# A change to a kernel

A Trainium2 kernel in Tile. Each change is traced through the code before it is run; then its result is given, and at the end why.

## The inputs

From the reference program:

~~~python
D_MODEL = 2048
BATCH = 1
SEQ = 256
DEPTH = 1
HEAD_DIM = 128
N_HEADS_DIFF = 6
N_HEADS_MOBA = 4
N_HEADS_DIL = 6
N_SELF_HEADS = N_HEADS_DIFF + N_HEADS_MOBA + N_HEADS_DIL
W_DIFF = N_HEADS_DIFF * HEAD_DIM
W_MOBA = N_HEADS_MOBA * HEAD_DIM
W_DIL = N_HEADS_DIL * HEAD_DIM
MIX_WIDTH = W_DIFF + W_MOBA + W_DIL
DIFF_QK_DIM = HEAD_DIM // 2
Q_BLOCK = 128
MOBA_BLOCK = 256
MOBA_TOPK = 3
MOBA_Q_CHUNK = 64
DIL_PAIRS = ((128, 1), (512, 4), (2048, 16))
DIL_BLOCK = 128
N_BUCKETS = 32
REL_MAX_DIST = 2048
N_MEM = 256
N_MEM_HEADS = 4
MEM_WIDTH = N_MEM_HEADS * HEAD_DIM
D_FF = 5632
CONV_WIDTH = 3
NORM_EPS = 1e-6
NEG_INF = -1e30
kernel_name = 'hybrid_diff_moba_dilated_trunk'
_drawn_inputs = setup_inputs
def setup_inputs(seed: int = 0) -> dict:
    key = jax.random.key(seed)
    ks = jax.random.split(key, 19)
    f32 = jnp.float32
    def w(k, shape, fan_in):
        return jax.random.normal(k, shape, f32) * fan_in ** -0.5
    def gain(k, shape):
        return 1.0 + 0.02 * jax.random.normal(k, shape, f32)
    return {
        'x': jax.random.normal(ks[0], (BATCH, SEQ, D_MODEL), f32),
        'mem': jax.random.normal(ks[1], (BATCH, N_MEM, D_MODEL), f32),
        'w_in': w(ks[2], (DEPTH, D_MODEL, 3 * MIX_WIDTH), D_MODEL),
        'w_out': w(ks[3], (DEPTH, MIX_WIDTH, D_MODEL), MIX_WIDTH),
        'g_mix': gain(ks[4], (DEPTH, D_MODEL)),
        'diff_lambda': 0.1 * jax.random.normal(ks[5], (DEPTH, 4, DIFF_QK_DIM), f32),
        'diff_subln': gain(ks[6], (DEPTH, HEAD_DIM)),
        'rel_bias_table': 0.3 * jax.random.normal(ks[7], (N_BUCKETS, N_SELF_HEADS), f32),
        'g_cross': gain(ks[8], (DEPTH, D_MODEL)),
        'g_mem': gain(ks[9], (DEPTH, D_MODEL)),
        'w_cq': w(ks[10], (DEPTH, D_MODEL, MEM_WIDTH), D_MODEL),
        'w_ckv': w(ks[11], (DEPTH, D_MODEL, 2 * MEM_WIDTH), D_MODEL),
        'w_co': w(ks[12], (DEPTH, MEM_WIDTH, D_MODEL), MEM_WIDTH),
        'g_ffn': gain(ks[13], (DEPTH, D_MODEL)),
        'w_up': w(ks[14], (DEPTH, D_MODEL, 2 * D_FF), D_MODEL),
        'conv_w': w(ks[15], (DEPTH, CONV_WIDTH, D_FF), CONV_WIDTH),
        'conv_b': 0.01 * jax.random.normal(ks[16], (DEPTH, D_FF), f32),
        'w_down': w(ks[17], (DEPTH, D_FF, D_MODEL), D_FF),
        'g_final': gain(ks[18], (D_MODEL,)),
    }
def setup_inputs(seed=0):
    import zlib
    import numpy as np
    out = dict(_drawn_inputs(seed))
    spreads = {}
    factors = {'g_mix': 3.32,
     'diff_subln': 5.417,
     'g_cross': 8.0,
     'g_mem': 8.0,
     'g_ffn': 4.043,
     'conv_b': 28.277,
     'g_final': 8.083}
    for name, (base, spread) in spreads.items():
        noise = np.random.default_rng([zlib.crc32(name.encode()), seed]).standard_normal(out[name].shape)
        drawn = base * np.exp(spread * noise) if base else spread * noise
        out[name] = __import__('jax').numpy.asarray(drawn.astype(out[name].dtype))
    for name, factor in factors.items():
        out[name] = (out[name] * factor).astype(out[name].dtype)
    return out
~~~

## The kernel

This version passes the check below.

~~~python
import math
from contextlib import ExitStack
import numpy as np
import concourse.bass as bass
import concourse.tile as tile
from concourse import mybir
from concourse.masks import make_identity
from concourse._compat import with_exitstack
F32 = mybir.dt.float32
F32R = mybir.dt.float32r
AF = mybir.ActivationFunctionType
ALU = mybir.AluOpType
AX = mybir.AxisListType
P = 128
D = 2048
S = 256
NT = 2
KD = D // P
HA, HB, HC = 6, 4, 6
NH = HA + HB + HC
DFF = 5632
KF = DFF // P
CW = 3
NMH = 4
MW = NMH * P
NBUCK = 32
EPS = 1e-6
NEG = -1.0e30
LAM_INIT = 0.8 - 0.6 * math.exp(-0.3 * 0)
HALF = 1024
NRAW = 4
NSPLIT = 5
LEAD = 4
NACC = 5
MIX, MEM, CROSS, FFN = range(4)
GCOLS = 128
BUCKET_AT = list(range(17)) + [22, 30, 40, 54, 73, 99, 134, 182, 246]
RL = 384
def bias_constants():
    dist = 255 - np.arange(RL)
    bucket = np.searchsorted(np.array(BUCKET_AT), np.maximum(dist, 0), side="right") - 1
    onehot = np.zeros((NBUCK, RL), np.float32)
    onehot[bucket, np.arange(RL)] = dist >= 0
    add = np.full((NH, RL), NEG, np.float32)
    add[: HA + HB, dist >= 0] = 0.0
    times = (dist <= 128).astype(int) + (dist % 4 == 0) + (dist % 16 == 0)
    seen = (dist >= 0) & (times > 0)
    add[HA + HB :, seen] = np.log(times[seen].astype(np.float64)).astype(np.float32)
    return onehot, add
@with_exitstack
def trunk(ctx, tc, x, mem, w_in, w_out, diff_lambda, rel_bias_table, w_cq, w_ckv, w_co, w_up, conv, w_down,
          g_final, onehot, biasadd, out):
    nc = tc.nc
    PE, DVE, ACT, POOL, SP = nc.tensor, nc.vector, nc.scalar, nc.gpsimd, nc.sync
    PSUM = bass.MemoryType.PSUM
    cst = ctx.enter_context(tc.tile_pool(name="cst", bufs=1))
    wpool = ctx.enter_context(tc.tile_pool(name="wpool", bufs=1))
    tmp = ctx.enter_context(tc.tile_pool(name="tmp", bufs=1))
    buf0 = ctx.enter_context(tc.tile_pool(name="buf0", bufs=1))
    psum = ctx.enter_context(tc.tile_pool(name="psum", bufs=1, space=PSUM))
    dram = ctx.enter_context(tc.tile_pool(name="dram", bufs=1, space=bass.MemoryType.DRAM))
    att_ctx = ExitStack()
    buf1 = att_ctx.enter_context(tc.tile_pool(name="buf1", bufs=1))
    head_ctx = ExitStack()
    pools = {"att": head_ctx.enter_context(tc.tile_pool(name="heads", bufs=1))}
    ctx.enter_context(tc.manual_schedule())
    def acc_tile():
        return psum.tile([P, 512], F32, tag="acc", name="acc", bufs=NACC)
    def at_tile():
        return psum.tile([P, 512], F32, tag="at", name="at", bufs=8 - NACC)
    turn = [0]
    def any_tile():
        turn[0] += 1
        return (acc_tile if turn[0] % 8 < NACC else at_tile)()
    def small(n, name, bufs=4):
        return tmp.tile([P, n], F32, tag=f"sm_{name}", name=name, bufs=bufs)
    class Piece:
        def __init__(self, srcs, mm, extra=None, shift=0):
            self.srcs, self.mm, self.extra, self.shift = srcs, mm, extra, shift
            self.raw = None
            self.parts = [None, None]
    pieces = []
    def wsrc(w, row0, nk, col0, ncol):
        pitch = w.shape[-1]
        return bass.AP(tensor=w.tensor, offset=w.offset + row0 * pitch + col0,
                       ap=[[pitch, P], [P * pitch, nk], [1, ncol]])
    def new_raw(p):
        if p.raw is None:
            p.raw = wpool.tile([P, 2 * HALF], F32, tag="raw", name="raw", bufs=NRAW)
    def load(p):
        new_raw(p)
        at = 0
        for src in p.srcs:
            n = 1
            for _, c in src.ap[1:]:
                n *= c
            dst = p.raw[:, at:at + n]
            if len(src.ap) == 3:
                dst = dst.rearrange("p (k n) -> p k n", k=src.ap[1][1])
            SP.dma_start(dst, src)
            at += n
        assert at == 2 * HALF
    def load_half(p, h):
        new_raw(p)
        src = p.srcs[0]
        k = src.ap[1][1] // 2
        half = bass.AP(tensor=src.tensor, offset=src.offset + h * k * src.ap[1][0],
                       ap=[list(src.ap[0]), [src.ap[1][0], k], list(src.ap[2])])
        SP.dma_start(p.raw[:, h * HALF:(h + 1) * HALF].rearrange("p (k n) -> p k n", k=k), half)
    def part_tiles(p):
        return [wpool.tile([P, HALF + 256], F32R, tag=t, name=t, bufs=NSPLIT)[:, p.shift:p.shift + HALF] for t in ("hi", "lo")]
    def split_hi(p, h):
        hi, lo = part_tiles(p)
        ACT.copy(hi, p.raw[:, h * HALF:(h + 1) * HALF])
        p.parts[h] = (hi, lo)
        if p.extra is not None and h == 0:
            p.extra[0]()
    def split_lo(p, h):
        hi, lo = p.parts[h]
        DVE.tensor_tensor(lo, p.raw[:, h * HALF:(h + 1) * HALF], hi.bitcast(F32), op=ALU.subtract)
        if p.extra is not None and h == 0:
            p.extra[1]()
    pre, post = {}, {}
    def before(i, f):
        pre.setdefault(i, []).append(f)
    def after(i, f):
        post.setdefault(i, []).append(f)
    def now():
        return 2 * len(pieces)
    cur = [0]
    xin = cst.tile([P, GCOLS + KD * S], F32, name="xin")
    gT = xin[:, :4 * KD + 1]
    subg = gT[:, 4 * KD:]
    xT = xin[:, GCOLS:].rearrange("p (k n) -> p k n", k=KD)
    mhalf = cst.tile([P, 1], F32, name="mhalf")
    POOL.memset(mhalf, -0.5)
    ones = cst.tile([P, 1], F32, name="ones")
    POOL.memset(ones, 1.0)
    ident = cst.tile([P, P], F32, name="ident")
    make_identity(nc, ident)
    def rstd_of(ss, n, width, r=None):
        ms = small(width, f"ms{width}")
        DVE.tensor_scalar(ms, ss, 1.0 / n, EPS, op0=ALU.mult, op1=ALU.add)
        if r is None:
            r = small(width, f"rstd{width}")
        POOL.tensor_tensor(r, ms, mhalf.to_broadcast([P, width]) if width > 1 else mhalf, op=ALU.pow)
        return r
    def high(src, g, dst, k):
        ACT.activation(dst()[:, k, :S], src, AF.Copy, scale=gT[:, g * KD + k:g * KD + k + 1])
    def low(src, g, dst, k):
        DVE.scalar_tensor_tensor(dst()[:, k, S:], src, gT[:, g * KD + k:g * KD + k + 1], dst()[:, k, :S].bitcast(F32),
                                 op0=ALU.mult, op1=ALU.subtract)
    def put(i, src, g, dst, k):
        for j in range(2):
            after(i, lambda j=j: high(src(k + j), g, dst, k + j))
            before(i + 1, lambda j=j: low(src(k + j), g, dst, k + j))
    def xblock(k):
        return xT[:, k, :]
    rcol, rrow = {}, {}
    squares = {}
    def square_part(i, key, c, src):
        st = {}
        def square():
            tag, bufs = ("sq", 1) if c else ("sqsum", 2)
            st["t"] = t = pools["att"].tile([P, NT, 512], F32, tag=tag, name="sq", bufs=bufs).rearrange("p t n -> p (t n)")
            if not c:
                squares[key] = t
            ACT.activation(t, src(), AF.Square)
        after(i, square)
        if c:
            before(i + 1, lambda: DVE.tensor_tensor(squares[key], squares[key], st["t"], op=ALU.add))
    def norm_factors(i, key):
        st = {}
        def fold():
            q = squares[key]
            for n in (2 * S, S):
                DVE.tensor_tensor(q[:, :n], q[:, :n], q[:, n:2 * n], op=ALU.add)
        def total():
            st["s"] = at_tile()
            for t in range(NT):
                PE.matmul(st["s"][:, t:t + 1], squares[key][:, t * P:(t + 1) * P], ones, start=True, stop=True)
        def column():
            rcol[key] = tmp.tile([P, 2], F32, name=f"rcol_{key}")
            rstd_of(st["s"][:, :2], D, 2, rcol[key])
        def turn():
            st["p"] = at_tile()
            for t in range(NT):
                PE.matmul(st["p"][:, t * P:(t + 1) * P], rcol[key][:, t:t + 1].to_broadcast([P, P]), ident,
                          start=True, stop=True)
        def row():
            rrow[key] = tmp.tile([P, S], F32, tag="rrow", name="rrow", bufs=2)
            ACT.copy(rrow[key], st["p"][:, :S])
        before(i, fold)
        after(i, total)
        before(i + 1, column)
        after(i + 2, turn)
        after(i + 3, row)
    def square_sum(src, acc, n=512):
        junk = tmp.tile([P, 512], mybir.dt.bfloat16, tag="junk", name="junk", bufs=1)
        ACT.activation(junk[:, :n], src, AF.Square, accum_out=acc)
    def sources(w, ks, col0, ncol):
        srcs, at = [], 0
        while at < len(ks):
            n = 1
            while at + n < len(ks) and ks[at + n] == ks[at] + n:
                n += 1
            srcs.append(wsrc(w, ks[at] * P, n, col0, ncol))
            at += n
        return srcs
    def wstat_chunk(w, col0, src, evac, korder=tuple(range(KD)), bank=acc_tile, wide=True):
        accs = [None] * 4
        last = len(korder) // 4 - 1
        def mm(pi):
            def f(p, h):
                hi, lo = (a.rearrange("p (k n) -> p k n", k=2) for a in p.parts[h])
                if pi == 0 and h == 0:
                    accs[:] = [bank() for _ in range(4)]
                def high(n, j):
                    i = 4 * pi + 2 * h + j
                    w, x = hi[:, j, n * P:(n + 1) * P], src()[:, korder[i], :]
                    if wide:
                        PE.matmul(accs[n], w, x, start=(i == 0), stop=False)
                    else:
                        PE.matmul(accs[n][:, :S], w, x[:, :S], start=(i == 0), stop=False)
                        PE.matmul(accs[n][:, :S], w, x[:, S:], start=False, stop=False)
                def low(n, j):
                    i = 4 * pi + 2 * h + j
                    PE.matmul(accs[n][:, :S], lo[:, j, n * P:(n + 1) * P], src()[:, korder[i], :S], start=False,
                              stop=(i == len(korder) - 1))
                if cur[0] <= 2:
                    for j, f in (((0, high), (0, low), (1, high), (1, low)) if cur[0] == 0 else
                                 ((0, high), (1, high), (0, low), (1, low))):
                        for n in range(4):
                            f(n, j)
                    return
                for n in range(4):
                    for j in range(2):
                        high(n, j)
                        low(n, j)
                    if pi == last and h == 1:
                        evac(n, accs[n])
            return f
        for pi in range(last + 1):
            pieces.append(Piece(sources(w, korder[4 * pi:4 * pi + 4], col0, 512), mm(pi)))
    def astat_chunk(w, col0, ncol, src, evac, korder):
        accs = [None] * NT
        nk = 2 * HALF // ncol
        nkh = nk // 2
        last = len(korder) // nk - 1
        def mm(pi):
            def f(p, h):
                hi, lo = (a.rearrange("p (k n) -> p k n", k=nkh) for a in p.parts[h])
                for t in range(NT):
                    if pi == 0 and h == 0:
                        accs[t] = acc_tile()
                    o = accs[t][:, :ncol]
                    for j in range(nkh):
                        i = nk * pi + nkh * h + j
                        k = korder[i]
                        xh = src()[:, k, t * P:(t + 1) * P]
                        xl = src()[:, k, S + t * P:S + (t + 1) * P]
                        PE.matmul(o, xh, hi[:, j, :], start=(i == 0), stop=False)
                        PE.matmul(o, xh, lo[:, j, :], start=False, stop=False)
                        PE.matmul(o, xl, hi[:, j, :], start=False, stop=(i == len(korder) - 1))
                    if pi == last and h == 1:
                        evac(t, o)
            return f
        for pi in range(last + 1):
            pieces.append(Piece(sources(w, korder[pi * nk:(pi + 1) * nk], col0, ncol), mm(pi), shift=56))
    def merge(a):
        t = tmp.tile([P, S], F32, tag="mg", name="mg", bufs=4)
        ACT.copy(t, a[:, S:])
        DVE.tensor_tensor(t, a[:, :S], t, op=ALU.add)
        return t
    def turned(a):
        return a.rearrange("p (t n) -> p t n", t=2)[:, :, ::-1]
    def merge_to(n, place, a, scale, key, wait=0, order=lambda a: a):
        m = merge(a)
        before(cur[0] + 1 + wait + n // 2,
               lambda: DVE.scalar_tensor_tensor(place(), order(m), scale, order(rrow[key]), op0=ALU.mult,
                                                op1=ALU.mult))
    def high_low(hi, lo, x, scale=1.0):
        ACT.activation(hi, x, AF.Copy, scale=scale)
        DVE.scalar_tensor_tensor(lo, x, scale, hi.bitcast(F32), op0=ALU.mult, op1=ALU.subtract)
    qT, kT, vN = {}, {}, {}
    hT = {}
    mixed = {}
    cross = {}
    lam = small(1, "lam", 1)
    bias_dram = dram.tile([NH, RL], F32, name="bias_dram")
    BT = {}
    def load_bias(h):
        BT[h] = pools["att"].tile([P, S], F32, tag="bias", name="bias", bufs=4)
        src = bass.AP(tensor=bias_dram.tensor, offset=bias_dram.offset + h * RL, ap=[[1, P], [1, S]])
        SP.dma_start(BT[h], src)
    def store_high(h, dst, o, scale=1.0):
        ACT.activation(dst[:, h, :S], o, AF.Copy, scale=scale)
    def store_low(h, dst, o, scale=1.0):
        DVE.scalar_tensor_tensor(dst[:, h, S:], o, scale, dst[:, h, :S].bitcast(F32), op0=ALU.mult,
                                 op1=ALU.subtract)
    SEG = (slice(0, P), slice(P, 3 * P))
    def products(out, a, b, first=True, last=True):
        for i, (u, w) in enumerate(((0, 0), (0, 1), (1, 0))):
            PE.matmul(out, a[u], b[w], start=first and i == 0, stop=last and i == 2)
    def spare(n):
        return mixed["t"][:, HA + 2 * (n % 2):HA + 2 * (n % 2) + 2, :]
    def parts_high(n, h):
        for j, x in enumerate((qT[h], kT[h])):
            o = P * (1 - j)
            ACT.copy(spare(n)[:, j, o:S], x[:, o:])
    def parts_low(n, h):
        for j, x in enumerate((qT[h], kT[h])):
            o = P * (1 - j)
            DVE.tensor_tensor(spare(n)[:, j, S + o:], x[:, o:], spare(n)[:, j, o:S].bitcast(F32),
                              op=ALU.subtract)
    def scores(n, h, lo=0, hi=P):
        sp = at_tile()
        PE.matmul(sp[:, SEG[0]], qT[h][lo:hi, :P], kT[h][lo:hi, :P], start=True, stop=True)
        w = spare(n)[lo:hi]
        products(sp[:, SEG[1]], [w[:, 0, u * S + P:(u + 1) * S] for u in range(2)],
                 [w[:, 1, u * S:(u + 1) * S] for u in range(2)])
        return sp
    def biased(sp, b, nm):
        s = pools["att"].tile([P, RL], F32, tag="s", name="s", bufs=3)
        m = small(2, "m")
        for t, bt in enumerate((b[:, P:], b)):
            DVE.tensor_tensor_reduce(out=s[:, SEG[t]], in0=sp[:, SEG[t]], in1=bt, scale=1.0, scalar=-3.0e38,
                                     op0=ALU.add, op1=ALU.max, accum_out=m[:, t:t + 1])
        DVE.tensor_scalar_mul(nm, m, -1.0)
        return s
    def exps(s, nm, l):
        for t in range(2):
            ACT.activation(s[:, SEG[t]], s[:, SEG[t]], AF.Exp, bias=nm[:, t:t + 1], accum_out=l[:, t:t + 1])
    def transposed(s):
        pt = at_tile()
        for j in range(3):
            PE.transpose(pt[:, j * P:(j + 1) * P], s[:, j * P:(j + 1) * P], ident)
        return pt
    def copied(pt):
        t = pools["att"].tile([P, RL], F32, tag="pt", name="pt", bufs=4)
        ACT.copy(t.rearrange("p (j n) -> p j n", j=3), pt[:, :3 * P].rearrange("p (j n) -> p j n", j=3)[:, :, ::-1])
        return t
    def set_in(st, key, f):
        st[key] = f()
    def plain_head(i, n, h, v, vcol, ipv=0):
        st = {}
        def softmax():
            st["nm"], st["l"] = small(2, "nm"), small(2, "l2")
            st["s"] = biased(st["sp"], BT[h], st["nm"])
        def normal():
            r = small(2, "r2")
            DVE.reciprocal(r, st["l"])
            for t in range(2):
                DVE.tensor_scalar_mul(st["s"][:, SEG[t]], st["s"][:, SEG[t]], r[:, t:t + 1])
        def pv():
            pt, vv = st["pt"], vN[v]
            st["o"] = o = at_tile()
            c = slice(vcol * P, (vcol + 1) * P)
            PE.matmul(o[:, :S], vv[:, 0, c], pt[:, :S], start=True, stop=False)
            PE.matmul(o[:, P:S], vv[:, 1, c], pt[:, S:3 * P], start=False, stop=True)
        after(i - 1, lambda: parts_high(n, h))
        before(i, lambda: parts_low(n, h))
        after(i, lambda: set_in(st, "sp", lambda: scores(n, h)))
        before(i + 1, softmax)
        after(i + 1, lambda: exps(st["s"], st["nm"], st["l"]))
        before(i + 2, normal)
        after(i + 3, lambda: set_in(st, "tp", lambda: transposed(st["s"])))
        after(i + 4, lambda: set_in(st, "pt", lambda: copied(st["tp"])))
        j = max(i + 5, ipv)
        after(j, pv)
        after(j + 1, lambda: store_high(h, mixed["t"], st["o"][:, :S]))
        before(j + 2, lambda: store_low(h, mixed["t"], st["o"][:, :S]))
    def diff_head(i, n, h, v, vcol):
        st = {}
        def score():
            st["sp"] = [scores(n, h, 64 * c, 64 * c + 64) for c in range(2)]
        def softmax():
            st["nm"], st["l"] = small(4, "nm4"), small(4, "l4")
            st["s"] = [biased(st["sp"][c], BT[h], st["nm"][:, 2 * c:2 * c + 2]) for c in range(2)]
        def exp():
            for c in range(2):
                exps(st["s"][c], st["nm"][:, 2 * c:2 * c + 2], st["l"][:, 2 * c:2 * c + 2])
        def normal():
            r, rl = small(4, "r4"), small(2, "rl")
            DVE.reciprocal(r, st["l"])
            DVE.tensor_scalar_mul(rl, r[:, 2:], lam)
            s0, s1 = st["s"]
            for t in range(2):
                DVE.tensor_scalar_mul(s1[:, SEG[t]], s1[:, SEG[t]], rl[:, t:t + 1])
            for t in range(2):
                DVE.scalar_tensor_tensor(s0[:, SEG[t]], s0[:, SEG[t]], r[:, t:t + 1], s1[:, SEG[t]],
                                         op0=ALU.mult, op1=ALU.subtract)
        def pv():
            pt, vv = st["pt"], vN[v]
            st["o"] = o = at_tile()
            c = slice(vcol * P, (vcol + 1) * P)
            PE.matmul(o[:, :P], pt[:, :P], vv[:, 0, c], start=True, stop=True)
            PE.matmul(o[:, P:S], pt[:, P:S], vv[:, 0, c], start=True, stop=False)
            PE.matmul(o[:, P:S], pt[:, S:3 * P], vv[:, 1, c], start=False, stop=True)
        def square():
            st["ss"] = small(2, "ss2")
            for t in range(2):
                square_sum(st["o"][:, t * P:(t + 1) * P], st["ss"][:, t:t + 1], P)
        def factor():
            st["r"] = rstd_of(st["ss"], P, 2)
        def subnorm():
            st["on"] = pools["att"].tile([P, S], F32, tag="on", name="on", bufs=2)
            for t in range(2):
                DVE.tensor_scalar_mul(st["on"][:, t * P:(t + 1) * P], st["o"][:, t * P:(t + 1) * P],
                                      st["r"][:, t:t + 1])
        def turn():
            st["ot"] = at_tile()
            for t in range(2):
                PE.transpose(st["ot"][:, t * P:(t + 1) * P], st["on"][:, t * P:(t + 1) * P], ident)
        after(i - 1, lambda: parts_high(n, h))
        before(i, lambda: parts_low(n, h))
        after(i, score)
        before(i + 1, softmax)
        after(i + 1, exp)
        before(i + 2, normal)
        after(i + 3, lambda: set_in(st, "tp", lambda: transposed(st["s"][0])))
        after(i + 4, lambda: set_in(st, "pt", lambda: copied(st["tp"])))
        after(i + 5, pv)
        after(i + 6, square)
        before(i + 7, factor)
        before(i + 8, subnorm)
        after(i + 9, turn)
        after(i + 10, lambda: store_high(h, mixed["t"], st["ot"][:, :S], subg))
        before(i + 11, lambda: store_low(h, mixed["t"], st["ot"][:, :S], subg))
    def cross_head(i, h, ipv):
        st = {}
        def score():
            st["sp"] = sp = (acc_tile if h % 2 else at_tile)()
            q, k = qT["x", h], kT["x", h]
            for t in range(2):
                products(sp[:, t * S:(t + 1) * S], [q[:, u, t * P:(t + 1) * P] for u in range(2)],
                         [k[:, u, :] for u in range(2)])
        def maxima():
            m, st["nm"] = small(2, "m"), small(2, "nm")
            DVE.tensor_reduce(m, st["sp"].rearrange("p (t n) -> p t n", t=2), axis=AX.X, op=ALU.max)
            DVE.tensor_scalar_mul(st["nm"], m, -1.0)
        def exp():
            st["s"] = pools["att"].tile([P, 512], F32, tag="s", name="s", bufs=3)
            st["l"] = small(2, "l2")
            for t in range(2):
                sl = slice(t * S, (t + 1) * S)
                ACT.activation(st["s"][:, sl], st["sp"][:, sl], AF.Exp, bias=st["nm"][:, t:t + 1],
                               accum_out=st["l"][:, t:t + 1])
        def normal():
            r = small(2, "r2")
            DVE.reciprocal(r, st["l"])
            for t in range(2):
                sl = slice(t * S, (t + 1) * S)
                DVE.tensor_scalar_mul(st["s"][:, sl], st["s"][:, sl], r[:, t:t + 1])
        def turn():
            st["tp"] = (acc_tile if h % 2 else at_tile)()
            for t in range(2):
                for kb in range(2):
                    PE.transpose(st["tp"][:, (2 * kb + t) * P:(2 * kb + t + 1) * P],
                                 st["s"][:, (2 * t + kb) * P:(2 * t + kb + 1) * P], ident)
        pt = [lambda u=u: cross["t"][:, NMH + 2 * h + u, :] for u in range(2)]
        def low():
            DVE.tensor_tensor(pt[1](), st["tp"], pt[0]().bitcast(F32), op=ALU.subtract)
        def pv():
            vv = [cross["t"][:, 3 * NMH + 2 * u:3 * NMH + 2 * u + 2, h * P:(h + 1) * P] for u in range(2)]
            st["o"] = o = at_tile()
            for kb in range(2):
                products(o[:, :S], [x[:, kb, :] for x in vv], [x()[:, kb * S:(kb + 1) * S] for x in pt],
                         kb == 0, kb == 1)
            high_low(cross["t"][:, h, :S], cross["t"][:, h, S:], o[:, :S])
        after(i, score)
        before(i + 1, maxima)
        after(i + 1, exp)
        before(i + 2, normal)
        after(i + 2, turn)
        after(i + 3, lambda: ACT.copy(pt[0](), st["tp"]))
        before(i + 4, low)
        after(ipv, pv)
    def group(col0, nheads, h0, tag, qscale):
        def put(dst, h, scale):
            def f(n, a):
                dst[h] = t = pools["att"].tile([P, S], F32, tag="qk", name="qk", bufs=16)
                late = 6 if cur[0] < KD // 2 else 0
                if dst is qT:
                    merge_to(n, lambda: t.rearrange("p (t n) -> p t n", t=2), a, scale, "x", late, turned)
                else:
                    merge_to(n, lambda: t, a, scale, "x", late)
            return f
        puts = [put(qT, h0 + i, qscale) for i in range(nheads)] + [put(kT, h0 + i, 1.0) for i in range(nheads)]
        for c in range(2 * nheads // 4):
            wstat_chunk(w_in, col0 + c * 512, lambda: hT["h"], lambda n, a, c=c: puts[4 * c + n](n, a))
        vcol = col0 + 2 * nheads * P
        done = 0
        while done < nheads * P:
            ncol = min(512, nheads * P - done)
            key = (tag, done // 512)
            def evac(t, o, key=key, ncol=ncol):
                if t == 0:
                    vN[key] = pools["att"].tile([P, NT, 512], F32, tag="v", name="v", bufs=2)
                ACT.activation(vN[key][:, t, :ncol], o, AF.Copy, scale=rcol["x"][:, t:t + 1])
            astat_chunk(w_in, vcol + done, ncol, lambda: hT["h"], evac, list(range(KD)))
            done += ncol
    A0, B0, C0 = 0, 3 * HA * P, 3 * (HA + HB) * P
    group(A0, HA, 0, "A", 64 ** -0.5)
    startA = now()
    group(C0, HC, HA + HB, "C", P ** -0.5)
    startC = now()
    group(B0, HB, HA, "B", P ** -0.5)
    startB = now() - 8
    order = []
    for h in range(HA):
        i = startA + (0, 6, 11, 17, 22, 28)[h]
        order.append((i, h))
        diff_head(i, h, h, ("A", h // 4), h % 4)
    for j in range(HC):
        order.append((startC + 3 * j, HA + HB + j))
        plain_head(startC + 3 * j, HA + j, HA + HB + j, ("C", j // 4), j % 4)
    for j in range(HB):
        i = startB + (1, 3, 4, 6)[j]
        order.append((i, HA + j))
        plain_head(i, HA + HC + j, HA + j, ("B", 0), j, startB + 8)
    for i, h in order:
        after(i - 6, lambda h=h: load_bias(h))
    def add_out(c, wide=True):
        def evac(n, a):
            xk = xT[:, 4 * c + n, :]
            if wide:
                DVE.tensor_tensor(xk, a[:, S:], xk, op=ALU.add)
            DVE.tensor_tensor(xk, a[:, :S], xk, op=ALU.add)
        return evac
    def xpart(c):
        return xT[:, 4 * c:4 * c + 4, :].rearrange("p k n -> p (k n)")
    korder = list(range(HA)) + list(range(HA + HB, NH)) + list(range(HA, HA + HB))
    wstat_chunk(w_out, 0, lambda: mixed["t"], add_out(0), korder)
    memdone = now()
    for c in range(1, 4):
        wstat_chunk(w_out, c * 512, lambda: mixed["t"], add_out(c), korder)
    memx = {}
    def load_mem(i):
        memx[i] = pools["att"].tile([P, 4, S], F32, tag="mem", name="memx", bufs=1)
        SP.dma_start(memx[i], mem[:, 4 * i:4 * i + 4, :])
    def new_mem():
        hT["mem"] = buf0.tile([P, KD, 2 * S], F32R, tag="hT", name="hT")
    def open_cross():
        head_ctx.close()
        pools.update(att=att_ctx.enter_context(tc.tile_pool(name="cross", bufs=1)))
    after(memdone - 1, open_cross)
    after(memdone - 1, lambda: load_mem(0))
    before(memdone, new_mem)
    for i in range(4):
        at = memdone + 2 + 6 * i
        for c in range(2):
            put(at + c, lambda k, i=i: memx[i][:, k - 4 * i, :], MEM, lambda: hT["mem"], 4 * i + 2 * c)
        square_part(at + 1, "mem", i, lambda i=i: memx[i].rearrange("p k n -> p (k n)"))
        if i:
            after(at - 3, lambda i=i: load_mem(i))
    startX = now()
    norm_factors(memdone + 23, "mem")
    for c in range(4):
        square_part(memdone + 8 * c, "x1", c, lambda c=c: xpart(c))
    norm_factors(startX + 2, "x1")
    wstat_chunk(w_ckv, 0, lambda: hT["mem"], lambda n, a: put_qk(kT, n, a, 1.0, "mem"))
    def put_qk(dst, n, a, scale, key):
        m = merge(a)
        i = cur[0] + 1 + n // 2
        dst["x", n] = w = pools["att"].tile([P, 2, S], F32R, tag="qk", name="qk", bufs=2 * NMH)
        before(i, lambda: DVE.scalar_tensor_tensor(m, m, scale, rrow[key], op0=ALU.mult, op1=ALU.mult))
        after(i, lambda: ACT.copy(w[:, 0, :], m))
        before(i + 1, lambda: DVE.tensor_tensor(w[:, 1, :], m, w[:, 0, :].bitcast(F32), op=ALU.subtract))
    def new_h1():
        hT["h1"] = buf1.tile([P, KD, 2 * S], F32R, tag="hT", name="hT")
    before(startX, new_h1)
    for i in range(8):
        put(startX + i, xblock, CROSS, lambda: hT["h1"], 2 * i)
    wstat_chunk(w_cq, 0, lambda: hT["h1"], lambda n, a: put_qk(qT, n, a, P ** -0.5, "x1"))
    startV = now()
    def new_cross():
        cross["t"] = buf1.tile([P, KD, 2 * S], F32R, tag="hT", name="hT")
    def evac_v(u):
        def f(t, o):
            hi, lo = (cross["t"][:, 3 * NMH + 2 * w + t, u * S:(u + 1) * S] for w in range(2))
            high_low(hi, lo, o, rcol["mem"][:, t:t + 1])
        return f
    before(startV + 1, new_cross)
    for u in range(2):
        astat_chunk(w_ckv, MW + u * S, S, lambda: hT["mem"], evac_v(u), list(range(KD)))
    for h in range(NMH):
        cross_head(startV + (1, 1, 2, 2)[h], h, startV + (5, 6, 7, 7)[h])
    startO = now()
    for c in range(4):
        wstat_chunk(w_co, c * 512, lambda: cross["t"], add_out(c, False), list(range(NMH)), wide=False)
    startF = now()
    ffn = {}
    def new_h2():
        hT["h2"] = buf0.tile([P, KD, 2 * S], F32R, tag="hT", name="hT")
    before(startO + 1, new_h2)
    for c in range(8):
        put(startO + 2 + c, xblock, FFN, lambda: hT["h2"], 2 * c)
    for c in range(4):
        square_part(startO + 2 * c + 3, "x2", c, lambda c=c: xpart(c))
    def open_ffn():
        att_ctx.close()
        f = ctx.enter_context(tc.tile_pool(name="ffn", bufs=1))
        ffn["p"] = f
        ffn["a"] = f.tile([P, KF, S], F32, name="a")
    after(startF + 6, open_ffn)
    norm_factors(startF + 3, "x2")
    gate = {}
    def evac_g(c, n, a):
        m = merge(a)
        k = 4 * c + n
        def conv():
            DVE.tensor_tensor(m, m, rrow["x2"], op=ALU.mult)
            gate[k] = y = ffn["p"].tile([P, S], F32, tag="y", name="y", bufs=6)
            DVE.tensor_scalar(y, m, convT[:, k, CW - 1:CW], convT[:, k, CW:CW + 1], op0=ALU.mult, op1=ALU.add)
            for j in range(1, CW):
                DVE.scalar_tensor_tensor(y[:, j:], m[:, :S - j], convT[:, k, CW - 1 - j:CW - j], y[:, j:],
                                         op0=ALU.mult, op1=ALU.add)
        before(cur[0] + 1 + n, conv)
        after(cur[0] + 1 + n, lambda: ACT.activation(gate[k], gate[k], AF.Silu))
    def evac_u(c, n, a):
        m = merge(a)
        k = 4 * c + n
        def gated():
            DVE.tensor_tensor(m, m, rrow["x2"], op=ALU.mult)
            DVE.tensor_tensor(ffn["a"][:, k, :], m, gate.pop(k), op=ALU.mult)
        before(cur[0] + 1 + n, gated)
    for c in range(DFF // 512):
        wstat_chunk(w_up, c * 512, lambda: hT["h2"], lambda n, a, c=c: evac_g(c, n, a),
                    bank=any_tile)
        wstat_chunk(w_up, DFF + c * 512, lambda: hT["h2"], lambda n, a, c=c: evac_u(c, n, a),
                    bank=any_tile)
    back = {}
    def turn_blocks(k):
        if not k:
            t = buf0.tile([P, 2 * KD * S], F32, tag="hT", name="hT")
            back["blocks"] = t[:, :KD * S].rearrange("p (k j r) -> p k j r", k=KD, r=32)
            back["tok"] = t[:, KD * S:].rearrange("p (t n) -> p t n", t=NT)
        DVE.transpose(back["blocks"][:, k].rearrange("p j r -> p (j r)"), xT[:, k, :])
    def move_blocks(g, q):
        for t in range(NT):
            SP.dma_start(back["tok"][32 * q:32 * q + 32, t, :].rearrange("p (k g r) -> p k g r", k=KD, g=4)[:, :, g, :],
                         back["blocks"][32 * g:32 * g + 32, :, 4 * t + q, :])
    def xtok(t, c):
        return back["tok"][:, t, c * 512:(c + 1) * 512]
    startD = now()
    for k in range(KD):
        before(startD + 2 + k, lambda k=k: turn_blocks(k))
    for m in range(16):
        after(startD + 19 + 3 * m, lambda m=m: move_blocks(m // 4, m % 4))
    outs = {}
    parts = {}
    TAIL = 2
    def a_high(k):
        f = ffn["p"]
        hi = f.tile([P, S], F32R, tag="ah", name="ah", bufs=4)
        lo = f.tile([P, S], F32R, tag="al", name="al", bufs=4)
        ACT.copy(hi, ffn["a"][:, k, :])
        parts[k] = hi, lo
    def a_low(k):
        hi, lo = parts[k]
        DVE.tensor_tensor(lo, ffn["a"][:, k, :], hi.bitcast(F32), op=ALU.subtract)
    def down_mm(p, k, h, t, n, c0=0, c1=512, own=None):
        hi, lo = p.parts[h]
        ah, al = (a[:, t * P:(t + 1) * P] for a in parts[k])
        o, first = (outs[t, 2 * h + n][:, c0:c1], 0) if own is None else (own, KF - TAIL)
        wh, wl = (a[:, n * 512 + c0:n * 512 + c1] for a in (hi, lo))
        PE.matmul(o, ah, wh, start=(k == first), stop=False)
        PE.matmul(o, ah, wl, start=False, stop=False)
        PE.matmul(o, al, wh, start=False, stop=k == KF - 1 or (own is None and (t, 2 * h + n, k) == (1, 3, KF - TAIL - 1)))
    ss3 = small(10, "ss3", 1)
    fin = {}
    def finish(n, t, og, r, c0=0, c1=512, send=0):
        col = slice(n * 512 + c0, n * 512 + c1)
        if t and n:
            DVE.scalar_tensor_tensor(og[:, col], xtok(t, n)[:, c0:c1], r, gfin["t"][:, col], op0=ALU.mult, op1=ALU.mult)
        elif n == 0:
            ACT.activation(og[:, col], og[:, col], AF.Copy, scale=r)
        elif n == 1:
            DVE.tensor_scalar_mul(og[:, col], og[:, col], r)
        else:
            POOL.tensor_scalar_mul(og[:, col], og[:, col], r)
        if send is not None:
            col = slice(n * 512 + send, n * 512 + c1)
            SP.dma_start(out[t * P:(t + 1) * P, col], og[:, col])
    def gained(og, t, n):
        col = slice(n * 512, (n + 1) * 512)
        DVE.tensor_tensor(og[:, col], xtok(t, n), gfin["t"][:, col], op=ALU.mult)
    def down(k):
        def f(p, h):
            if k == 0 and h == 0:
                for t in range(NT):
                    for n in range(4):
                        outs[t, n] = any_tile()
            fin[k] = p
            if k < KF - TAIL:
                for t in range(NT):
                    for n in range(2):
                        down_mm(p, k, h, t, n)
            elif k == KF - 1 and h == 1:
                done = None
                DVE.tensor_tensor(xtok(1, 3), outs[1, 3], xtok(1, 3), op=ALU.add)
                for t in range(NT):
                    og = wpool.tile([P, 2 * HALF], F32, tag="raw", name="raw", bufs=NRAW)
                    ms = small(2, "msf")
                    ss = ss3[:, 5 * t:5 * t + 5]
                    parts_of = ((0, 0, 512), (1, 0, 512), (2, 0, 512)) + (((3, 0, 256), (3, 256, 512)) if t else ((3, 0, 512),))
                    for i, (n, c0, c1) in enumerate(parts_of):
                        own = any_tile()[:, :c1 - c0] if (t, n) == (1, 3) else None
                        for kk in range(KF - TAIL, KF):
                            down_mm(fin[kk], kk, n // 2, t, n % 2, c0, c1, own)
                        xc = xtok(t, n)[:, c0:c1]
                        if own is None:
                            own = outs[t, n][:, c0:c1]
                        DVE.tensor_tensor(xc, own, xc, op=ALU.add)
                        square_sum(xc, ss[:, i:i + 1], c1 - c0)
                        if done:
                            for m in ((2, 0), (3, 1), (), (), ())[i]:
                                finish(m, *done)
                        if not t or n < 1:
                            gained(og, t, n)
                    DVE.reduce_sum(ms[:, 0:1], ss[:, :3], axis=AX.X)
                    DVE.tensor_scalar(ms[:, 0:1], ms[:, 0:1], 1.0 / D, EPS, op0=ALU.mult, op1=ALU.add)
                    if t:
                        DVE.scalar_tensor_tensor(ms[:, 0:1], ss[:, 3:4], 1.0 / D, ms[:, 0:1], op0=ALU.mult, op1=ALU.add)
                    DVE.scalar_tensor_tensor(ms[:, 1:2], ss[:, i:i + 1], 1.0 / D, ms[:, 0:1], op0=ALU.mult, op1=ALU.add)
                    r = small(1, "rfin")
                    POOL.tensor_tensor(r, ms[:, 1:2], mhalf, op=ALU.pow)
                    done = t, og, r
                for n, c0, c1, send in ((2, 0, 256, 0), (0, 0, 512, 0), (2, 256, 512, None), (3, 0, 512, -256), (1, 0, 512, 0)):
                    finish(n, *done, c0, c1, send)
        return f
    for k in range(KF):
        src = bass.AP(tensor=w_down.tensor, offset=w_down.offset + k * P * D, ap=[[D, P], [1, D]])
        pieces.append(Piece([src], down(k), (lambda k=k: a_high(k), lambda k=k: a_low(k))))
    gfin = {}
    def load_final():
        gfin["t"] = ffn["p"].tile([P, D + 8], F32, name="gfin")[:, :D]
        SP.dma_start(gfin["t"], bass.AP(tensor=g_final.tensor, offset=g_final.offset, ap=[[0, P], [1, D]]))
    after(startF + 10, load_final)
    def load_x(a, n):
        c = slice(GCOLS + a * S if a else 0, GCOLS + (a + n) * S)
        SP.dma_start(xin[:, c], x[:, c])
    def load_block(eng, p, k):
        new_raw(p)
        src = p.srcs[0]
        eng.dma_start(p.raw[:, k * 512:(k + 1) * 512],
                      bass.AP(tensor=src.tensor, offset=src.offset + k * src.ap[1][0],
                              ap=[list(src.ap[0]), list(src.ap[2])]))
    load_x(0, 1)
    load_block(ACT, pieces[0], 0)
    load_x(1, 1)
    load_block(SP, pieces[0], 1)
    ACT.copy(small(1, "first", 1), mhalf)
    load_x(2, 2)
    load_block(SP, pieces[0], 2)
    load_block(SP, pieces[0], 3)
    load_x(4, 2)
    load_half(pieces[1], 0)
    load_x(6, 2)
    load_half(pieces[1], 1)
    load_x(8, 4)
    load_half(pieces[2], 0)
    load_half(pieces[2], 1)
    load_x(12, 4)
    warm = acc_tile()
    for _ in range(24):
        PE.transpose(warm[:, :P], ident, ident)
    hT["h"] = buf0.tile([P, KD, 2 * S], F32R, tag="hT", name="hT")
    def put_x(k):
        for f in (high, low):
            for j in range(2):
                f(xblock(k + j), MIX, lambda: hT["h"], k + j)
    def split(i):
        if i == 2:
            p = pieces[1]
            p.parts[0] = hi, lo = part_tiles(p)
            for c in (slice(0, 512), slice(512, HALF)):
                ACT.copy(hi[:, c], p.raw[:, c])
                DVE.tensor_tensor(lo[:, c], p.raw[:, c], hi[:, c].bitcast(F32), op=ALU.subtract)
            return
        split_hi(pieces[i // 2], i % 2)
        split_lo(pieces[i // 2], i % 2)
    def put_high(k):
        high(xblock(k), MIX, lambda: hT["h"], k)
    def put_low(k):
        low(xblock(k), MIX, lambda: hT["h"], k)
    p = pieces[0]
    for h in range(2):
        p.parts[h] = hi, lo = part_tiles(p)
        if h:
            put_high(2)
            put_high(3)
        for j in range(2):
            k = 2 * h + j
            c = slice(j * 512, (j + 1) * 512)
            r = p.raw[:, h * HALF + j * 512:h * HALF + (j + 1) * 512]
            if h == 0:
                put_high(k)
            n = 2 if k == 0 else 1
            for i in range(n):
                w = 512 // n
                ACT.copy(hi[:, j * 512 + i * w:j * 512 + (i + 1) * w], r[:, i * w:(i + 1) * w])
            put_low(k)
            DVE.tensor_tensor(lo[:, c], r, hi[:, c].bitcast(F32), op=ALU.subtract)
    load(pieces[3])
    nload = 4
    for i in range(3):
        for j in range(2):
            after(i, lambda h=2 * i + j: (put_x(2 * h + 4), split(h + 2)))
    for c in range(4):
        t = pools["att"].tile([P, NT, 512], F32, tag="v", name="sq", bufs=2).rearrange("p t n -> p (t n)")
        POOL.tensor_tensor(t, xpart(c), xpart(c), op=ALU.mult)
        if c:
            POOL.tensor_tensor(squares["x"], squares["x"], t, op=ALU.add)
        else:
            squares["x"] = t
    norm_factors(10, "x")
    mixed["t"] = buf1.tile([P, KD, 2 * S], F32R, tag="hT", name="hT")
    table = cst.tile([NBUCK, NH], F32, name="table")
    convT = cst.tile([P, KF, CW + 1], F32, name="convT")
    oh = pools["att"].tile([P, RL], F32, tag="s", name="s", bufs=3)[:NBUCK]
    badd = pools["att"].tile([P, RL], F32, tag="s", name="s", bufs=3)[:NH]
    lp = pools["att"].tile([P, S], F32, tag="on", name="on", bufs=2).rearrange("p (a b) -> p a b", a=4)
    def load_small():
        SP.dma_start(table, rel_bias_table)
        SP.dma_start(oh, onehot)
        SP.dma_start(badd, biasadd)
        SP.dma_start(lp, bass.AP(tensor=diff_lambda.tensor, offset=diff_lambda.offset, ap=[[0, P], [64, 4], [1, 64]]))
        SP.dma_start(convT, conv)
    after(6, load_small)
    def setup_small():
        DVE.tensor_scalar_mul(subg, subg, 1.0 - LAM_INIT)
        e = small(2, "lamsum", 1)
        for i in range(2):
            j = tmp.tile([P, 64], F32, tag="lj", name="lj", bufs=1)
            DVE.tensor_tensor_reduce(out=j, in0=lp[:, 2 * i, :], in1=lp[:, 2 * i + 1, :], scale=1.0, scalar=0.0,
                                     op0=ALU.mult, op1=ALU.add, accum_out=e[:, i:i + 1])
        ACT.activation(e, e, AF.Exp)
        DVE.tensor_tensor(lam, e[:, 0:1], e[:, 1:2], op=ALU.subtract)
        DVE.tensor_scalar_add(lam, lam, LAM_INIT)
        pr = at_tile()
        PE.matmul(pr[:NH, :RL], table, oh, start=True, stop=True)
        rev = pools["att"].tile([P, RL], F32, tag="s", name="s", bufs=3)[:NH]
        DVE.tensor_tensor(rev, pr[:NH, :RL], badd, op=ALU.add)
        POOL.dma_start(bias_dram, rev)
    after(15, setup_small)
    nsplit = 8
    for i in range(2 * len(pieces)):
        cur[0] = i
        new = []
        while nsplit < min(2 * len(pieces), i + 1 + LEAD if i > 2 else 0):
            while nload < len(pieces) and nload <= nsplit // 2 + NRAW - 2:
                load(pieces[nload])
                nload += 1
            new.append((pieces[nsplit // 2], nsplit % 2))
            nsplit += 1
        for p, h in new:
            split_hi(p, h)
        for f in pre.pop(i, []):
            f()
        for p, h in new:
            split_lo(p, h)
        pieces[i // 2].mm(pieces[i // 2], i % 2)
        for f in post.pop(i, []):
            f()
    assert not pre and not post, (sorted(pre), sorted(post))
def packed(a):
    return a.reshape(-1, P, a.shape[-1]).transpose(1, 0, 2)
def kernel(**inputs):
    import concourse.bacc as bacc
    from concourse.bass_utils import run_bass_kernel_spmd
    v = {name: np.asarray(a) for name, a in inputs.items()}
    gains = [packed(v[n][0][:, None])[:, :, 0] for n in ("g_mix", "g_mem", "g_cross", "g_ffn")]
    x = np.zeros((P, GCOLS + KD * S), np.float32)
    x[:, :4 * KD + 1] = np.concatenate(gains + [v["diff_subln"][0][:, None]], axis=1)
    x[:, GCOLS:] = packed(v["x"][0].T).reshape(P, -1)
    conv = packed(np.concatenate([v["conv_w"][0], v["conv_b"]], axis=0).T)
    onehot, add = bias_constants()
    arrays = {"x": x, "mem": packed(v["mem"][0].T), "w_in": v["w_in"][0],
              "w_out": v["w_out"][0], "diff_lambda": v["diff_lambda"][0], "rel_bias_table": v["rel_bias_table"],
              "w_cq": v["w_cq"][0], "w_ckv": v["w_ckv"][0], "w_co": v["w_co"][0], "w_up": v["w_up"][0],
              "conv": conv, "w_down": v["w_down"][0], "g_final": v["g_final"], "onehot": onehot, "biasadd": add}
    arrays = {f"in_{name}": np.ascontiguousarray(a) for name, a in arrays.items()}
    nc = bacc.Bacc("TRN2", target_bir_lowering=False, num_devices=1, dynamic_dma_scratch_size=4096)
    args = [nc.dram_tensor(name, a.shape, mybir.dt.from_np(a.dtype), kind="ExternalInput").ap()
            for name, a in arrays.items()]
    args.append(nc.dram_tensor("out_0", (S, D), F32, kind="ExternalOutput").ap())
    with tile.TileContext(nc) as tc:
        trunk(tc, *args)
    r = run_bass_kernel_spmd(nc, [arrays], core_ids=[0])
    return np.asarray(r.results[0]["out_0"]).reshape(1, S, D)
~~~

## The check

Each version is built for the chip and then run in the instruction-level simulator with its race detector on. The run must end, and the outputs must be finite and agree with the reference within bounds. A version can fail by a data race, a semaphore race, a deadlock, NaN or inf, wrong values, a read of memory that it has not written, or a refusal by the build. The simulator fills memory that was never written with NaN and refuses most reads of bytes that still belong to an earlier tile. Tile gives a tile its slot at its first write; tiles of one tag take their slots in the order in which the code first writes them, while other ready work may be reordered; a deadlock over slots is found when the kernel is built. The race detector takes semaphore waits and drains, with what follows from them, as order. Queue order serves between TensorE's matmuls and transposes, except in the row-tile case below; on another engine it does not order a compute instruction's write after an earlier compute instruction's read, whatever the distance. It also counts as data races, when nothing orders them, two engines on one PSUM bank and 32-partition quadrant, reads included; two matmuls from different row tiles of one tiling mode into one bank and quadrant; and two Pool instructions in which different Q7 cores both read or both write the same 16 partitions, the cores being counted from each operand's start partition. A wait on an engine's compute instruction covers its earlier compute instructions. Most reads of SBUF or PSUM bytes last written under another tensor's name are refused, padding included.

## Change 1, to the kernel above

~~~diff
--- before.py
+++ after.py
@@ -154,6 +154,9 @@
         for j in range(2):
             after(i, lambda j=j: high(src(k + j), g, dst, k + j))
             before(i + 1, lambda j=j: low(src(k + j), g, dst, k + j))
+    def features(pool):
+        t = pool.tile([P, KD * 2 * S + 256], F32R, tag="hT", name="hT")
+        return t[:, 4:4 + KD * 2 * S].rearrange("p (k n) -> p k n", k=KD)
     def xblock(k):
         return xT[:, k, :]
     rcol, rrow = {}, {}
@@ -161,7 +164,7 @@
     def square_part(i, key, c, src):
         st = {}
         def square():
-            tag, bufs = ("sq", 1) if c else ("sqsum", 2)
+            tag, bufs = ("v", 2) if key == "x" else ("sq", 1) if c else ("sqsum", 2)
             st["t"] = t = pools["att"].tile([P, NT, 512], F32, tag=tag, name="sq", bufs=bufs).rearrange("p t n -> p (t n)")
             if not c:
                 squares[key] = t
@@ -266,7 +269,7 @@
                         evac(t, o)
             return f
         for pi in range(last + 1):
-            pieces.append(Piece(sources(w, korder[pi * nk:(pi + 1) * nk], col0, ncol), mm(pi), shift=56))
+            pieces.append(Piece(sources(w, korder[pi * nk:(pi + 1) * nk], col0, ncol), mm(pi), shift=60))
     def merge(a):
         t = tmp.tile([P, S], F32, tag="mg", name="mg", bufs=4)
         ACT.copy(t, a[:, S:])
@@ -480,7 +483,7 @@
         def put(dst, h, scale):
             def f(n, a):
                 dst[h] = t = pools["att"].tile([P, S], F32, tag="qk", name="qk", bufs=16)
-                late = 6 if cur[0] < KD // 2 else 0
+                late = 7 if cur[0] < KD // 2 else 0
                 if dst is qT:
                     merge_to(n, lambda: t.rearrange("p (t n) -> p t n", t=2), a, scale, "x", late, turned)
                 else:
@@ -540,7 +543,7 @@
         memx[i] = pools["att"].tile([P, 4, S], F32, tag="mem", name="memx", bufs=1)
         SP.dma_start(memx[i], mem[:, 4 * i:4 * i + 4, :])
     def new_mem():
-        hT["mem"] = buf0.tile([P, KD, 2 * S], F32R, tag="hT", name="hT")
+        hT["mem"] = features(buf0)
     def open_cross():
         head_ctx.close()
         pools.update(att=att_ctx.enter_context(tc.tile_pool(name="cross", bufs=1)))
@@ -568,14 +571,14 @@
         after(i, lambda: ACT.copy(w[:, 0, :], m))
         before(i + 1, lambda: DVE.tensor_tensor(w[:, 1, :], m, w[:, 0, :].bitcast(F32), op=ALU.subtract))
     def new_h1():
-        hT["h1"] = buf1.tile([P, KD, 2 * S], F32R, tag="hT", name="hT")
+        hT["h1"] = features(buf1)
     before(startX, new_h1)
     for i in range(8):
         put(startX + i, xblock, CROSS, lambda: hT["h1"], 2 * i)
     wstat_chunk(w_cq, 0, lambda: hT["h1"], lambda n, a: put_qk(qT, n, a, P ** -0.5, "x1"))
     startV = now()
     def new_cross():
-        cross["t"] = buf1.tile([P, KD, 2 * S], F32R, tag="hT", name="hT")
+        cross["t"] = features(buf1)
     def evac_v(u):
         def f(t, o):
             hi, lo = (cross["t"][:, 3 * NMH + 2 * w + t, u * S:(u + 1) * S] for w in range(2))
@@ -592,7 +595,7 @@
     startF = now()
     ffn = {}
     def new_h2():
-        hT["h2"] = buf0.tile([P, KD, 2 * S], F32R, tag="hT", name="hT")
+        hT["h2"] = features(buf0)
     before(startO + 1, new_h2)
     for c in range(8):
         put(startO + 2 + c, xblock, FFN, lambda: hT["h2"], 2 * c)
@@ -633,7 +636,7 @@
     back = {}
     def turn_blocks(k):
         if not k:
-            t = buf0.tile([P, 2 * KD * S], F32, tag="hT", name="hT")
+            t = buf0.tile([P, 2 * KD * S + 256], F32, tag="hT", name="hT")[:, :2 * KD * S]
             back["blocks"] = t[:, :KD * S].rearrange("p (k j r) -> p k j r", k=KD, r=32)
             back["tok"] = t[:, KD * S:].rearrange("p (t n) -> p t n", t=NT)
         DVE.transpose(back["blocks"][:, k].rearrange("p j r -> p (j r)"), xT[:, k, :])
@@ -766,7 +769,7 @@
     warm = acc_tile()
     for _ in range(24):
         PE.transpose(warm[:, :P], ident, ident)
-    hT["h"] = buf0.tile([P, KD, 2 * S], F32R, tag="hT", name="hT")
+    hT["h"] = features(buf0)
     def put_x(k):
         for f in (high, low):
             for j in range(2):
@@ -809,14 +812,9 @@
         for j in range(2):
             after(i, lambda h=2 * i + j: (put_x(2 * h + 4), split(h + 2)))
     for c in range(4):
-        t = pools["att"].tile([P, NT, 512], F32, tag="v", name="sq", bufs=2).rearrange("p t n -> p (t n)")
-        POOL.tensor_tensor(t, xpart(c), xpart(c), op=ALU.mult)
-        if c:
-            POOL.tensor_tensor(squares["x"], squares["x"], t, op=ALU.add)
-        else:
-            squares["x"] = t
-    norm_factors(10, "x")
-    mixed["t"] = buf1.tile([P, KD, 2 * S], F32R, tag="hT", name="hT")
+        square_part(8 + c // 2, "x", c, lambda c=c: xpart(c))
+    norm_factors(11, "x")
+    mixed["t"] = features(buf1)
     table = cst.tile([NBUCK, NH], F32, name="table")
     convT = cst.tile([P, KF, CW + 1], F32, name="convT")
     oh = pools["att"].tile([P, RL], F32, tag="s", name="s", bufs=3)[:NBUCK]
~~~

### Trace

1. The hunks, in order.
- `features(pool)`: new; tag "hT" tiles grow to 8448 elements a partition, viewed from element 4.
- `square_part`: key "x" takes tag "v", `bufs=2`, in the heads pool.
- `astat_chunk`: `shift` 56 becomes 60 in the "hi"/"lo" tiles.
- `group.put`: `late` 6 becomes 7.
- `new_mem`, `new_h1`, `new_cross`, `new_h2`, `hT["h"]`, `mixed["t"]`: all through `features`.
- `turn_blocks`: 8448 elements, viewed from 0.
- Prologue: the Pool squares go; `square_part(8 + c // 2, "x", ...)` uses ScalarE and VectorE; `norm_factors` moves from 10 to 11.

2. The removed block. It wrote tag "v" tiles t0..t3 in the order mult t0, mult t1, add(t0,t1), mult t2, add(t0,t2), mult t3, add. With two slots, t0 holds one throughout, and each later tile is read by its add before the next is written. Its waits on the `xin` loads Tile derives again for the new readers.

3. The new order of writes. `after(i, square)` and `before(i + 1, add)` with i = 8, 8, 9, 9:
- post(8): `ACT.activation(t0 ... Square)`, then t1.
- pre(9): `DVE.tensor_tensor(squares[key], squares[key], st["t"], op=ALU.add)` with t1. Each call has its own `st`, so the right tile is added.
- post(9): Square into t2, then Square into t3.
- pre(10): add(t0,t2), then add(t0,t3).
- pre(11): `fold` reads and writes t0; post(11): `total` reads t0 on TensorE.

4. The slots of "v" (`bufs=2`). t0 takes slot A and keeps it until `total` in post(11). t1 takes B and frees it after its add in pre(9). t2 takes B. t3 is written in post(9), while t0 is live in A and t2 is live in B. Its last reader, add(t0,t2), stands later in the code, in pre(10). Slot A cannot come free, since add(t0,t3) needs t3 itself. So Square t3 must wait for add(t0,t2) on VectorE. Is that a cycle?

5. If ready work were reordered freely, add(t0,t2) depends only on Square t2 and the earlier add; it would run, free B, and t3 would proceed. The kernel, however, is traced under `ctx.enter_context(tc.manual_schedule())`. The builder's code for that mode is not printed. The kernel's whole `before`/`after` structure places instructions by hand, so the case of queues kept in code order is followed next. The Trainium skill's page "PSUM — Partial Sum Buffer" states that the ScalarE and VectorE queues are strict FIFO.

6. Step 10 in code order. The loop runs `split_hi(p, h)` for `new`, then `pre.pop(i)`, then `split_lo`. At i = 10, `nsplit` is 14 and the bound is `i + 1 + LEAD` = 15, so one half is split: `ACT.copy(hi, ...)` comes on ScalarE after Square t3. On VectorE the order is pre(10), then `split_lo` of half 14, which needs that copy. The adds come before `split_lo`, so this half does not block them.

7. What stands ahead of the adds on VectorE? In pre(10): the `merge_to` callbacks registered during the loop are appended after those registered at setup. For the first chunk, evacuated at `cur[0]` = 7, they land at 7 + 1 + 7 + n // 2 = 15, 15, 16, 16. `put` and `put_qk` register nothing at 10. So pre(10) is add(t0,t2), add(t0,t3). Before them: `split_lo` of half 13 at step 9, which needs `split_hi` of half 13, issued on ScalarE at the start of step 9, ahead of post(9). Step 9's `mm` has pi = 0, h = 1 and calls no `evac`. post(9) holds only the two squares (`load_bias` starts at `startA - 6` = 24 + 8 + 4 − 6 = 30). Nothing ahead of add(t0,t2) on VectorE waits on Square t3 or on anything behind it on ScalarE. With per-engine queues, add(t0,t2) runs, B frees and t3 is written, so no cycle of engines forms.

8. One risk remains from step 4: a builder that hands out slots while walking a single code order would meet the t3 write with no release traced before it and report a deadlock. Does the passing code already wait forward in this way? Tag "qk"/"mg" is a test. `merge` takes "mg", `bufs=4`: chunk 0 fills all four at step 7, and their readers ran at 14, 14, 15, 15 with `late` = 6. Chunk 1 evacuates in `mm` at step 15, after pre(15). The value 6 was thus the largest at which all four were read before the next four writes.

9. With `late` = 7 the readers are in pre(15) for n = 0, 1 and pre(16) for n = 2, 3. In `mm` at step 15 (pi = 3, h = 1) `evac` runs for n = 0..3, and each `merge` writes a new "mg" tile: m4, m5, m6, m7. m4 and m5 take the slots of m0 and m1, read in pre(15). m6 needs the slot of m2, whose reader, the `scalar_tensor_tensor` into `qT[2]`, is in pre(16).

10. The queues at that point. ScalarE: `ACT.copy(t, a[:, S:])` for m6 waits for the release of m2. VectorE in code order: add m4, add m5, `DVE.tensor_tensor(t, a[:, :S], t, op=ALU.add)` for m6, add m7, then pre(16) with the readers of m2 and m3. The add for m6 waits on the ScalarE copy into m6, that copy waits on the reader of m2, and that reader is behind the add for m6 in the same FIFO queue. In code order this is a closed cycle. Moving the pre(16) readers ahead of the m6 add would open it, which a manual schedule gives no printed line to do.

11. Was the shift needed for data? `norm_factors(11)` writes `rrow["x"]` in post(14), so the first reader must be at pre(15) or later; `late` = 7 meets this, and no KeyError arises. `rcol["x"]` is written in pre(12), long before the V evacuation at step 31.

12. Alignment. The 4-element offset is 16 bytes and `shift=60` is 240 bytes, both multiples of the 4-byte element, the rule the Trainium skill's page "SBUF — State Buffer" gives. 60 + 1024 ≤ 1280 and 4 + 8192 ≤ 8448 keep both views in bounds; padding is never read.

13. Space. buf0 and buf1 grow by 1 KiB a partition each. The largest phase, FFN: cst 16896 + about 1400, wpool 32768 + 51200, buf0 33792, ffn 45056 + 6144 + 8192 + 8224, tmp about 8500, about 207 KiB against 220 KiB (224 less the 4 KiB scratch). The heads phase is near 210 KiB. Both fit.

14. Weighing. The "v" shortage at t3 resolves across engines (step 7), unless slot handout itself stops there, which would also be a deadlock. The "mg" shortage of steps 9–10 closes a cycle through VectorE's own queue when code order is kept. Alignment, space and values hold. The forecast is a deadlock over slots, found at build; a pass needs the scheduler to lift the pre(16) readers.

Verdict before the run: it deadlocks (chance of passing: 14 in 100).

### Result

The version deadlocked.

~~~text
DeadlockException: Deadlock detected!
Tile mg_599 (needed by I-600, InstTensorCopy from kernel.py::275) is waiting for a slot of tag 'mg' (without tag= or offset=, a tile's tag is its name) of pool 'tmp' (bufs=4); all of that tag's slots are held by mg_384, mg_392, mg_583, mg_591.
Tile raw_718 (needed by I-719, InstDMACopy from kernel.py::100) is waiting for a slot of tag 'raw' (without tag= or offset=, a tile's tag is its name) of pool 'wpool' (bufs=4); all of that tag's slots are held by raw_499, raw_548, raw_624, raw_676.
Tile acc_637 (needed by I-650, InstMatmult from kernel.py::225) is waiting for a slot of tag 'acc' (without tag= or offset=, a tile's tag is its name) of pool 'psum' (bufs=5); all of that tag's slots are held by acc_403, acc_404, acc_634, acc_635, acc_636.
If the tiles on a line above must be live at the same time, raise bufs= for their tag or give some of them another tag.
  line 887, in kernel: with tile.TileContext(nc) as tc:
~~~

## Trying a fix

Steps 9 and 10 found this: mg_599 is m6, held out by m2 and m3 (mg_384, mg_392) and by m4 and m5 (mg_583, mg_591). The raw and acc lines likely follow. Taking `n // 2` off `late` puts all four readers in pre(15), without another slot.

~~~diff
--- before.py
+++ after.py
@@ -484,5 +484,5 @@
             def f(n, a):
                 dst[h] = t = pools["att"].tile([P, S], F32, tag="qk", name="qk", bufs=16)
-                late = 7 if cur[0] < KD // 2 else 0
+                late = 7 - n // 2 if cur[0] < KD // 2 else 0
                 if dst is qT:
                     merge_to(n, lambda: t.rearrange("p (t n) -> p t n", t=2), a, scale, "x", late, turned)
~~~

The readers now come at 7 + 1 + 7 = 15 for every n, after `rrow["x"]` is written in post(14) and before step 15 evacuates, so all four "mg" slots can come free in order. No memory is added. The "v" wait of step 4 is not in the message, though it comes earlier in the code. What remains is a fault that the deadlock hid, such as a race around the new squares; that does not look likely. Chance of passing: 85 in 100.

The patched version passed the check.

The run confirms that all four readers at step 15 end the deadlock and that no second fault that the check sees was hidden behind it; the patched version was not run on a chip. The patch cures the fault and keeps the rest of the change; for n = 2 and 3 `late` is 6 again, so their readers stay at step 15 as before the change. It gives up the one-step stagger of chunk 0's readers over steps 15 and 16. Six "mg" slots would also end the deadlock on paper, untested.

## Why change 1 failed

A slot of a tag frees only after its tile's last use, and no instruction that this use queues behind may wait for that slot, directly or through another engine; `bufs=4` and `merge_to`'s `cur[0] + 1 + wait + n // 2` decide it. Before the change `late = 6` put chunk 0's readers at 14, 14, 15, 15, all before `mm` at step 15, and `norm_factors(10, "x")` wrote `rrow["x"]` after step 13, in time.

On a chip. The build stops while the instructions are being ordered, so no program exists and nothing reaches a chip.

The trace in hindsight. The forecast was right; steps 9 and 10 decided it with the real cause.

Step 13 is false in "The largest phase, FFN" and "heads phase is near 210 KiB". The heads pool takes 41472 bytes and buf1 33792, about 215 KiB on the trace's own other terms, above FFN's 207 and still under 220.

Steps 5 and 10 rested on the unprinted `manual_schedule`. The result settles that the step-16 readers were not lifted.

The "v" doubt of steps 4, 8 and 14 is settled too. The message lists no "v" wait, and the patched version passes with the same four squares on two slots.

To carry over. When a hand-placed reader is moved to a later step under `manual_schedule`, count the slots of each tag it releases against the next writes of that tag. Then check whether an instruction that waits for the new tile, directly or through another engine, stands ahead of that reader in its queue.
